# A change to a kernel

A Trainium2 kernel in Tile. Each change is traced through the code before it is run; then its result is given, and at the end why.

## The inputs

From the reference program:

~~~python
D_MODEL = 1024
BATCH = 1
SEQ = 512
DEPTH = 1
HEAD_DIM = 64
N_Q_HEADS = 16
N_KV_HEADS = 4
GROUP = N_Q_HEADS // N_KV_HEADS
ATTN_WIDTH = N_Q_HEADS * HEAD_DIM
KV_WIDTH = N_KV_HEADS * HEAD_DIM
WINDOW = 128
BLOCK = 128
CONV_CH = D_MODEL
CONV_WIDTH = 31
D_FF = 4 * D_MODEL
N_BUCKETS = 32
MAX_DISTANCE = 128
EPS = 1e-6
NEG = -1e30
Q_END = ATTN_WIDTH
K_END = Q_END + KV_WIDTH
V_END = K_END + KV_WIDTH
GLU_END = V_END + 2 * CONV_CH
IN_WIDTH = GLU_END + 2 * D_MODEL
kernel_name = "hybrid_swa_sink_conformer_gated_block"
_drawn_inputs = setup_inputs
def setup_inputs(seed: int = 0) -> dict:
    key = jax.random.key(seed)
    ks = jax.random.split(key, 20)
    f32 = jnp.float32
    def nrm(k, shape, scale):
        return jax.random.normal(k, shape, f32) * scale
    L = DEPTH
    return {
        "x": nrm(ks[0], (BATCH, SEQ, D_MODEL), 1.0),
        "norm_mix_g": 1.0 + nrm(ks[1], (L, D_MODEL), 0.02),
        "w_in": nrm(ks[2], (L, D_MODEL, IN_WIDTH), D_MODEL ** -0.5),
        "q_norm_g": 1.0 + nrm(ks[3], (L, HEAD_DIM), 0.02),
        "k_norm_g": 1.0 + nrm(ks[4], (L, HEAD_DIM), 0.02),
        "attn_sinks": nrm(ks[5], (L, N_Q_HEADS), 0.5),
        "rel_bias": nrm(ks[6], (N_BUCKETS, N_Q_HEADS), 0.5),
        "w_attn_o": nrm(ks[7], (L, ATTN_WIDTH, D_MODEL), ATTN_WIDTH ** -0.5),
        "w_dw": nrm(ks[8], (L, CONV_WIDTH, CONV_CH), CONV_WIDTH ** -0.5),
        "b_dw": nrm(ks[9], (L, CONV_CH), 0.02),
        "conv_ln_g": 1.0 + nrm(ks[10], (L, CONV_CH), 0.02),
        "conv_ln_b": nrm(ks[11], (L, CONV_CH), 0.02),
        "w_conv_out": nrm(ks[12], (L, CONV_CH, D_MODEL), CONV_CH ** -0.5),
        "w_out": nrm(ks[13], (L, D_MODEL, D_MODEL), D_MODEL ** -0.5),
        "norm_mlp_g": 1.0 + nrm(ks[14], (L, D_MODEL), 0.02),
        "w_ff1": nrm(ks[15], (L, D_MODEL, D_FF), D_MODEL ** -0.5),
        "w_ff2": nrm(ks[16], (L, D_FF, D_MODEL), D_FF ** -0.5),
    }
def setup_inputs(seed=0):
    import zlib
    import numpy as np
    out = dict(_drawn_inputs(seed))
    spreads = {}
    factors = {'norm_mix_g': 6.096,
     'q_norm_g': 8.0,
     'k_norm_g': 8.0,
     'attn_sinks': 41.795,
     'b_dw': 14.329,
     'conv_ln_g': 29.256,
     'conv_ln_b': 28.194,
     'norm_mlp_g': 8.787}
    for name, (base, spread) in spreads.items():
        noise = np.random.default_rng([zlib.crc32(name.encode()), seed]).standard_normal(out[name].shape)
        drawn = base * np.exp(spread * noise) if base else spread * noise
        out[name] = __import__('jax').numpy.asarray(drawn.astype(out[name].dtype))
    for name, factor in factors.items():
        out[name] = (out[name] * factor).astype(out[name].dtype)
    return out
~~~

## The kernel

This version passes the check below. Parts that the changes do not touch are left out, as marked.

~~~python
from contextlib import ExitStack
import concourse.bass as bass
import concourse.tile as tile
from concourse import mybir
from concourse.masks import make_identity
from concourse._compat import with_exitstack
F32 = mybir.dt.float32
F32R = mybir.dt.float32r
I32 = mybir.dt.int32
AF = mybir.ActivationFunctionType
ALU = mybir.AluOpType
AX = mybir.AxisListType
PSUM = bass.MemoryType.PSUM
DRAM = bass.MemoryType.DRAM
P = 128
S = 512
NT = 4
D = 1024
KD = 8
HD = 64
NQ = 16
NG = 4
GRP = 4
CW = 31
PAD = CW - 1
DFF = 4096
EPS = 1e-6
NEG = -1e30
Q_END = 1024
K_END = 1280
V_END = 1536
A_END = 2560
GLU_END = 3584
GA_END = 4608
UNIT0 = 42
END = 152
RATES = ((16, 1.0), (42, 1.7), (152, 1.3), (1e9, 1.8))
WARM = 18
EARLY = 3
ENG = mybir.EngineType
START_ENGINES = {ENG.PE, ENG.DVE, ENG.Activation, ENG.Pool}
SIDE = 4
LINE = 256
LEAD = 128
SROW = 264
RSQRT_MAGIC = float(0x5F3759DF)
# ... lines 47 to 69 left out
):
    nc = tc.nc
    ve, se, ge, pe = nc.vector, nc.scalar, nc.gpsimd, nc.tensor
    x = x[0]
    w_in, w_attn_o, w_conv_out = w_in[0], w_attn_o[0], w_conv_out[0]
    w_out, w_ff1, w_ff2 = w_out[0], w_ff1[0], w_ff2[0]
    lead = ctx.enter_context(tc.tile_pool(name="lead", bufs=1))
    lead.tile([P, LEAD // 4], F32, name="lead")
    wp = ctx.enter_context(tc.tile_pool(name="wp", bufs=3))
    keep = ctx.enter_context(tc.tile_pool(name="keep", bufs=1))
    sm = ctx.enter_context(tc.tile_pool(name="sm", bufs=2))
    sm.tile([P, LEAD // 4], F32, name="even", bufs=1)
    dr = ctx.enter_context(tc.tile_pool(name="dr", bufs=1, space=DRAM))
    ident = keep.tile([P, P], F32, name="ident")
    make_identity(nc, ident)
    ident_r = keep.tile([P, P], F32R, name="ident_r")
    ve.tensor_copy(ident_r, ident)
    ones = keep.tile([P, P], F32, name="ones")
    ge.memset(ones, 1.0 / D)
    def bc(ap, n):
        return ap.partition_broadcast(n)
    def whole_lines(pool, p, w, name, **kw):
        full = -(-4 * w // LINE) * LINE // 4
        return pool.tile([p, full], F32, name=name, **kw)[:, 0:w]
    def rsqrt(ms, w, tag):
        y = sm.tile([P, w], F32, name=f"y_{tag}", tag=f"y{w}")
        a = sm.tile([P, w], F32, name=f"a_{tag}", tag=f"a{w}")
        yi = y.bitcast(I32)
        ve.tensor_scalar(out=yi, in0=ms.bitcast(I32), scalar1=1, scalar2=None, op0=ALU.logical_shift_right)
        ve.tensor_scalar(out=yi, in0=yi, scalar1=-1.0, scalar2=RSQRT_MAGIC, op0=ALU.mult, op1=ALU.add)
        for _ in range(3):
            ve.tensor_tensor(out=a, in0=y, in1=y, op=ALU.mult)
            ve.scalar_tensor_tensor(out=a, in0=a, scalar=-0.5, in1=ms, op0=ALU.mult, op1=ALU.mult)
            ve.scalar_tensor_tensor(out=y, in0=a, scalar=1.5, in1=y, op0=ALU.add, op1=ALU.mult)
        return y
# ... lines 105 to 107 left out
    def rsqrt_root(y, ms, w, tag):
        a = sm.tile([P, w], F32, name=f"a_{tag}", tag=f"a{w}")
        ve.reciprocal(y, y)
        ve.tensor_tensor(out=a, in0=y, in1=y, op=ALU.mult)
        ve.scalar_tensor_tensor(out=a, in0=a, scalar=-0.5, in1=ms, op0=ALU.mult, op1=ALU.mult)
        ve.scalar_tensor_tensor(out=y, in0=a, scalar=1.5, in1=y, op0=ALU.add, op1=ALU.mult)
        return y
    def rsqrt_pool(ss, n, w, tag):
        ms = sm.tile([P, w], F32, name=f"ms_{tag}", tag=f"ms{w}")
        y = sm.tile([P, w], F32, name=f"y_{tag}", tag=f"y{w}")
        a = sm.tile([P, w], F32, name=f"a_{tag}", tag=f"a{w}")
        yi = y.bitcast(I32)
        ge.tensor_scalar(out=ms, in0=ss, scalar1=1.0 / n, scalar2=EPS, op0=ALU.mult, op1=ALU.add)
        ge.tensor_scalar(out=yi, in0=ms.bitcast(I32), scalar1=-0.5, scalar2=RSQRT_MAGIC, op0=ALU.mult, op1=ALU.add)
# ... lines 122 to 127 left out
    def mean_eps(ss, n, w, tag):
        ms = sm.tile([P, w], F32, name=f"ms_{tag}", tag=f"ms{w}")
        ve.tensor_scalar(out=ms, in0=ss, scalar1=1.0 / n, scalar2=EPS, op0=ALU.mult, op1=ALU.add)
        return ms
    def split(raw_ap, shape, name, lo_eng, hi_fn=se.copy):
        wh = wp.tile(shape, F32R, name=f"wh_{name}", tag="wh")
        wl = wp.tile(shape, F32R, name=f"wl_{name}", tag="wl")
        hi_fn(wh, raw_ap)
        lo_eng.tensor_tensor(out=wl, in0=raw_ap, in1=wh.bitcast(F32), op=ALU.subtract)
        return wh, wl
    def stationary_tiles(w, c0, n_tiles, name, lo_eng=None):
        for ch in range(n_tiles // 2):
            raw = wp.tile([P, KD, 256], F32, name=f"raw_{name}_{ch}", tag="raw", bufs=2)
            cols = slice(c0 + ch * 256, c0 + ch * 256 + 256)
            for kh in range(2):
                nc.sync.dma_start(
                    raw[:, 4 * kh:4 * kh + 4, :],
                    w[512 * kh:512 * kh + 512, cols].rearrange("(k p) c -> p k c", p=P),
                )
            for j in range(2):
                yield split(raw[:, :, j * P:(j + 1) * P], [P, KD, P], f"{name}_{ch}_{j}", lo_eng or ge)
    def moving_pieces(w, r0, nk, c0, width, name, lo_eng=None):
        kk = 1024 // width
        for ch in range(nk // (2 * kk)):
            raw = wp.tile([P, 2 * kk, width], F32, name=f"rawm_{name}_{ch}", tag="raw", bufs=2)
            for j in range(2):
                r = r0 + (ch * 2 + j) * kk * P
                nc.sync.dma_start(
                    raw[:, j * kk:(j + 1) * kk, :],
                    w[r:r + kk * P, c0:c0 + width].rearrange("(k p) c -> p k c", p=P),
                )
            for j in range(2):
                yield split(raw[:, j * kk:(j + 1) * kk, :], [P, kk, width], f"{name}_{ch}_{j}", lo_eng or ge)
    def mm_T(ps, wh, wl, ah, al, cols=slice(0, S), nk=KD):
        for k in range(nk):
            pe.matmul(ps, wh[:, k, :], ah[:, k, cols], start=(k == 0), stop=False)
            pe.matmul(ps, wh[:, k, :], al[:, k, cols], start=False, stop=False)
            pe.matmul(ps, wl[:, k, :], ah[:, k, cols], start=False, stop=(k == nk - 1))
    def mm_M(ps, ah, al, wh, wl, first, last):
        pe.matmul(ps, ah, wh, start=first, stop=False)
        pe.matmul(ps, ah, wl, start=False, stop=False)
        pe.matmul(ps, al, wh, start=False, stop=last)
    def transpose_split(ps_pool, src, dst_h, dst_l, t, tag, pt="tr"):
        for half in range(2):
            tp = ps_pool.tile([P, 4, P], F32, name=f"tp_{tag}_{half}", tag=pt)
            for j in range(4):
                k = half * 4 + j
                pe.transpose(tp[:, j, :], src[half][:, j * P:(j + 1) * P], ident)
            hs = dst_h[:, half * 4:half * 4 + 4, t * P:(t + 1) * P]
            se.copy(hs, tp)
            ve.tensor_tensor(out=dst_l[:, half * 4:half * 4 + 4, t * P:(t + 1) * P],
                             in0=tp, in1=hs.bitcast(F32), op=ALU.subtract)
    gp = ExitStack()
    gpool = gp.enter_context(tc.tile_pool(name="gpool", bufs=1))
    p1, p2, pps = ExitStack(), ExitStack(), ExitStack()
    att = p1.enter_context(tc.tile_pool(name="att", bufs=1))
    aux = ctx.enter_context(tc.tile_pool(name="aux", bufs=2, space=PSUM))
    ps1 = pps.enter_context(tc.tile_pool(name="ps1", bufs=2, space=PSUM))
    warm = ps1.tile([P, P], F32, name="warm", tag="s")
    for _ in range(WARM):
        pe.matmul(warm, ident, ident, start=True, stop=True)
    def load_x(t):
        xt_t = keep.tile([P, D], F32, name=f"x_{t}", tag="at", bufs=4)
        nc.sync.dma_start(xt_t, x[t * P:(t + 1) * P, :])
        return xt_t
    def load_kv(raw, c0, kh):
        nc.sync.dma_start(raw[:, 4 * kh:4 * kh + 4, :],
                          w_in[512 * kh:512 * kh + 512, c0:c0 + 256].rearrange("(k p) c -> p k c", p=P))
    xt = [load_x(0)]
    gmix = att.tile([P, D], F32, name="gmix", tag="pt", bufs=3)
    kw_raw = wp.tile([P, KD, 256], F32, name="raw_k", tag="raw", bufs=2)
# ... lines 199 to 202 left out
    vw_raw = wp.tile([P, KD, 256], F32, name="raw_v", tag="raw", bufs=2)
# ... lines 204 to 206 left out
    rows = att.tile([P, D], F32, name="rows", tag="qraw", bufs=2)
    rb_sink = whole_lines(keep, P, LINE // 4, "rb_sink")
    rb = rb_sink[0:32, 16:16 + NQ]
    oh = sm.tile([32, P], F32, name="oh", tag="osb", bufs=1)
    gq = keep.tile([P, HD], F32, name="gq")
    gk = keep.tile([P, HD], F32, name="gk")
# ... lines 213 to 215 left out
    nc.sync.dma_start(nsink, bc(attn_sinks[0], P))
    nc.sync.dma_start(rows[0:CW, :], w_dw[0])
    nc.sync.dma_start(rows[CW:CW + 1, :], b_dw)
    nc.sync.dma_start(rows[CW + 1:CW + 2, :], conv_ln_g)
    nc.sync.dma_start(rows[CW + 2:CW + 3, :], conv_ln_b)
    nc.sync.dma_start(rb, rel_bias)
    nc.sync.dma_start(oh, onehot)
    uTh = keep.tile([P, KD, S], F32R, name="uTh", tag="act", bufs=2)
    uTl = keep.tile([P, KD, S], F32R, name="uTl", tag="act", bufs=2)
    kTh = gpool.tile([P, NG, S], F32R, name="kTh", tag="kT", bufs=2)
    kTl = gpool.tile([P, NG, S], F32R, name="kTl", tag="kT", bufs=2)
    vv = att.tile([P, NT, NG, 2 * HD], F32R, name="vv")
    kraw = att.tile([P, NT, 256], F32, name="kraw", tag="s4", bufs=2)
    ssk = sm.tile([P, 16], F32, name="ssk", tag="ss16")
    kw = [gpool.tile([P, KD, 256], F32R, name=f"kw{i}", tag="gate", bufs=2) for i in range(2)]
    def heads_raw(ps, raw, ss, t):
        se.copy(raw[:, t, :], ps)
        sq = sm.tile([P, 256], F32, name="sq", tag="sq", bufs=1)
        se.activation(sq, ps, AF.Square)
        return lambda: ve.tensor_reduce(out=ss[:, 4 * t:4 * t + 4], in_=sq.rearrange("p (h d) -> p h d", d=HD),
                                        axis=AX.X, op=ALU.add)
    def proj_token(ps, t, pieces):
        kk = pieces[0][0].shape[1]
        for k in range(KD):
            wh, wl = pieces[k // kk]
            mm_M(ps, uTh[:, k, t * P:(t + 1) * P], uTl[:, k, t * P:(t + 1) * P],
                 wh[:, k % kk, :], wl[:, k % kk, :], k == 0, k == KD - 1)
    us = {}
    def x_square(t, ss):
        us[t] = att.tile([P, D], F32, name=f"u_{t}", tag="pt", bufs=3)
        se.activation(us[t], xt[t], AF.Square, accum_out=ss)
        se.activation(root[t], ss, AF.Sqrt, scale=1.0 / D, bias=epsc)
    def x_scale(t, rs):
        ve.scalar_tensor_tensor(out=us[t], in0=xt[t], scalar=rs, in1=gmix, op0=ALU.mult, op1=ALU.mult)
    def x_trans(t):
        transpose_split(ps1, (us[t][:, 0:S], us[t][:, S:D]), uTh, uTl, t, f"u{t}")
    def hi_lo(dst, raw, j, hi_fn, lo_eng):
        ks = slice(4 * j, 4 * j + 4)
        hi_fn(dst[0][:, ks, :], raw[:, ks, :])
        return lambda: lo_eng.tensor_tensor(out=dst[1][:, ks, :], in0=raw[:, ks, :],
                                            in1=dst[0][:, ks, :].bitcast(F32), op=ALU.subtract)
    def tok_proj(t, w, name):
        ps = ps1.tile([P, 256], F32, name=f"ps_{name}_{t}", tag="mm")
        for k in range(KD):
            ah, al = uTh[:, k, t * P:(t + 1) * P], uTl[:, k, t * P:(t + 1) * P]
            pe.matmul(ps, ah, w[0][:, k, :], start=(k == 0), stop=False)
            pe.matmul(ps, al, w[0][:, k, :], start=False, stop=False)
        yield
        for k in range(KD):
            pe.matmul(ps, uTh[:, k, t * P:(t + 1) * P], w[1][:, k, :], start=False, stop=(k == KD - 1))
        yield ps
    def k_proj(t):
        *_, ps = tok_proj(t, kw, "k")
        return heads_raw(ps, kraw, ssk, t)
    def v_proj(t):
        steps = tok_proj(t, vw, "v")
        next(steps)
        yield
        pv = next(steps).rearrange("p (g d) -> p g d", d=HD)
        vh = vv[:, t, :, 0:HD]
        se.copy(vh, pv)
        yield
        ve.tensor_tensor(out=vv[:, t, :, HD:2 * HD], in0=pv, in1=vh.bitcast(F32), op=ALU.subtract)
        yield
    vw = [att.tile([P, KD, 256], F32R, name=f"vw{i}", tag="qT", bufs=2) for i in range(2)]
    ss0 = sm.tile([P, 1], F32, name="ss0", tag="ss1")
    ss1 = sm.tile([P, 1], F32, name="ss1", tag="ss1")
    ss2 = sm.tile([P, 2], F32, name="ss2")
    roots = sm.tile([P, NT], F32, name="roots")
    root = [roots[:, t:t + 1] for t in range(NT)]
    events = []
    def at(pos, fn, *args):
        events.append((pos, len(events), fn, args))
    NR = CW + 3
    wcol = whole_lines(keep, P, KD * NR, "wcol").rearrange("p (k n) -> p k n", n=NR)
    lnh = eps_ln[:, 16:16 + KD * 2].rearrange("p (k n) -> p k n", n=2)
    rel = att.tile([NQ, 3 * P], F32, name="rel", tag="bias")
    rel_d = dr.tile([NQ, 3 * P], F32, name="rel_d")
    def columns():
        wc_ps = ps1.tile([P, KD, NR], F32, name="wc_ps", tag="s")
        for k in range(KD):
            pe.transpose(wc_ps[:, k, :], rows[0:NR, k * P:(k + 1) * P], ident[0:NR, 0:NR])
        rel_ps = ps1.tile([P, P], F32, name="rel_ps", tag="s")
        pe.matmul(rel_ps[0:NQ, :], rb, oh, start=True, stop=True)
        ve.memset(rel, NEG)
        ve.tensor_copy(wcol, wc_ps)
        ve.tensor_scalar(out=wcol[:, :, 0:CW], in0=wc_ps[:, :, 0:CW], scalar1=0.5, scalar2=None, op0=ALU.mult)
        ve.tensor_scalar(out=lnh, in0=wc_ps[:, :, CW + 1:CW + 3], scalar1=0.5, scalar2=None, op0=ALU.mult)
        ve.tensor_copy(rel[:, P:2 * P], rel_ps[0:NQ, :])
        nc.sync.dma_start(rel_d, rel)
    def rep(ap, n):
        return ap.unsqueeze(2).to_broadcast([P, 16, n])
    biases = {}
    def load_bias(g):
        b = biases[g] = att.tile([P, GRP, 2 * P], F32, name=f"bias_{g}", tag="bias")
        nc.sync.dma_start(b, bass.AP(tensor=rel_d.tensor, offset=rel_d.offset + g * GRP * 3 * P,
                                     ap=[[1, P], [3 * P, GRP], [1, 2 * P]]))
    k2 = {}
    k3 = kraw.rearrange("p t (g d) -> p (t g) d", d=HD)
    def k_norm():
        ve.scalar_tensor_tensor(out=gk, in0=gk, scalar=HD ** -0.5, in1=gq, op0=ALU.mult, op1=ALU.mult)
        ve.tensor_scalar(out=nsink, in0=nsink, scalar1=-1.0, scalar2=None, op0=ALU.mult)
        rk = rsqrt(mean_eps(ssk, HD, 16, "k"), 16, "k")
        ve.tensor_tensor(out=k3, in0=k3, in1=rep(rk, HD), op=ALU.mult)
        ve.tensor_tensor(out=k3, in0=k3, in1=gk.unsqueeze(1).to_broadcast([P, 16, HD]), op=ALU.mult)
    def k_hi(j):
        if j == 0:
            k2["h"] = att.tile([P, 16, 2, HD], F32R, name="k2h", tag="qs")
            k2["l"] = gpool.tile([P, 16, 2, HD], F32R, name="k2l", tag="gate", bufs=2)
        se.copy(k2["h"][:, :, j, :], k3)
    def k_lo(j):
        ge.tensor_tensor(out=k2["l"][:, :, j, :], in0=k3, in1=k2["h"][:, :, j, :].bitcast(F32), op=ALU.subtract)
    def k_stage(nm, dst, g):
        tp = ps1.tile([P, S], F32R, name=f"ktp_{nm}{g}", tag="tr")
        for t in range(NT):
            pe.transpose(tp[:, t * P:(t + 1) * P],
                         k2[nm][:, t * NG + g].rearrange("p a d -> p (a d)"), ident_r)
        se.copy(dst[:, g, :], tp.bitcast(F32))
# ... lines 334 to 342 left out
    T_SHAPE, Q_SHAPE = [P, KD, P], [P, 4, 256]
    uses = []
    chunks = []
    pieces = {}
    def chunk(name, w, c0):
        chunks.append((name, w, c0))
        return len(chunks) - 1
    def use(ch, j, shape, b0, b1):
        uses.append((ch, j, shape, b0, b1))
        return len(uses) - 1
    raws = {}
    def load(ch):
        name, w, c0 = chunks[ch]
        raw = raws[ch] = wp.tile([P, KD, 256], F32, name=f"raw_{name}", tag="raw", bufs=2)
        for kh in range(2):
            nc.sync.dma_start(raw[:, 4 * kh:4 * kh + 4, :],
                              w[512 * kh:512 * kh + 512, c0:c0 + 256].rearrange("(k p) c -> p k c", p=P))
    def piece_of(u):
        ch, j, shape, _, _ = uses[u]
        return raws[ch][:, :, j * P:(j + 1) * P] if shape is T_SHAPE else raws[ch][:, 4 * j:4 * j + 4, :]
    def split_hi(u):
        ch, j, shape, _, _ = uses[u]
        n = f"{chunks[ch][0]}_{j}"
        pieces[u] = (wp.tile(shape, F32R, name=f"wh_{n}", tag="wh"), wp.tile(shape, F32R, name=f"wl_{n}", tag="wl"))
        se.copy(pieces[u][0], piece_of(u))
    def split_lo(u):
        ge.tensor_tensor(out=pieces[u][1], in0=piece_of(u), in1=pieces[u][0].bitcast(F32), op=ALU.subtract)
    pool_of = {"mm": ps1}
    def T_tile(u, b, name, ah, al, evac, *args, late=0.2):
        cell = {}
        def step(i):
            if i == 0:
                cell["ps"] = pool_of["mm"].tile([P, S], F32, name=f"ps_{name}", tag="mm")
            ps, (wh, wl) = cell["ps"], pieces[u]
            if b == WO:
                for k in range(4 * (i % 2), 4 * (i % 2) + 4):
                    if i < 2:
                        pe.matmul(ps, wh[:, k, :], ah(k), start=(k == 0), stop=False)
                        pe.matmul(ps, wl[:, k, :], ah(k), start=False, stop=False)
                    else:
                        pe.matmul(ps, wh[:, k, :], al(k), start=False, stop=(k == KD - 1))
                return
            for k in (2 * i, 2 * i + 1):
                pe.matmul(ps, wh[:, k, :], ah(k), start=(k == 0), stop=False)
                pe.matmul(ps, wh[:, k, :], al(k), start=False, stop=False)
                pe.matmul(ps, wl[:, k, :], ah(k), start=False, stop=(k == KD - 1))
        for i in range(4):
            at(b + i, step, i)
        at(b + 4 + late, lambda: evac(cell["ps"], *args))
    def u_h(k):
        return uTh[:, k, :]
    def u_l(k):
        return uTl[:, k, :]
    hh = [None] * KD
    ready = [0] * KD
    cps, side = {}, {}
    csum = gpool.tile([P, S], F32, name="csum")
    def glu_gate(ps, ct):
        h = hh[ct] = gpool.tile([P, PAD + S], F32, name=f"h_{ct}", tag="h", bufs=KD)
        ge.memset(h[:, 0:PAD], 0.0)
        se.activation(h[:, PAD:], ps, AF.Tanh, scale=0.5)
    def glu_value(ps, ct):
        h = hh[ct]
        ve.scalar_tensor_tensor(out=h[:, PAD:], in0=h[:, PAD:], scalar=1.0, in1=ps, op0=ALU.add, op1=ALU.mult)
    attnT = [None] * NG
    qTs, state = {}, {}
    def q_step(g, us_, t, i):
        if i == 0:
            if t == 0:
                state["qraw", g] = att.tile([P, NT, 256], F32, name=f"qraw_{g}", tag="qraw", bufs=2)
                state["ssq", g] = sm.tile([P, 16], F32, name=f"ssq_{g}", tag="ss16")
            state["ps"] = ps1.tile([P, 256], F32, name=f"ps_q{g}_{t}", tag="mm")
        ps = state["ps"]
        for k in range(4 * i, 4 * i + 4):
            wh, wl = pieces[us_[k // 4]]
            mm_M(ps, uTh[:, k, t * P:(t + 1) * P], uTl[:, k, t * P:(t + 1) * P],
                 wh[:, k % 4, :], wl[:, k % 4, :], k == 0, k == KD - 1)
        if i == 1:
            state["sum", g, t] = heads_raw(ps, state["qraw", g], state["ssq", g], t)
    def q_sum(g, t):
        state["sum", g, t]()
    def q_root(g):
        state["rq", g] = rsqrt_pool(state["ssq", g], HD, 16, f"q{g}")
    def q_scale(g):
        q3 = state["qraw", g].rearrange("p t (h d) -> p (t h) d", d=HD)
        ge.tensor_tensor(out=q3, in0=q3, in1=rep(state["rq", g], HD), op=ALU.mult)
    def q_hi(g):
        qs = att.tile([P, 16, 2, HD], F32R, name=f"qs_{g}", tag="qs")
        qTs[g] = [qs, None]
        se.copy(qs[:, :, 0, :], state["qraw", g].rearrange("p t (h d) -> p (t h) d", d=HD))
    def q_lo(g):
        qs = qTs[g][0]
        ge.tensor_tensor(out=qs[:, :, 1, :], in0=state["qraw", g].rearrange("p t (h d) -> p (t h) d", d=HD),
                         in1=qs[:, :, 0, :].bitcast(F32), op=ALU.subtract)
    def q_stage(g, h):
        qs = qTs[g][0]
        if h == 0:
            qTs[g][1] = att.tile([P, GRP, NT, P], F32R, name=f"qT_{g}", tag="qT", bufs=2)
        tp = ps1.tile([P, NT, P], F32R, name=f"qtp_{g}{h}", tag="tr")
        for t in range(NT):
            pe.transpose(tp[:, t, :], qs[:, t * GRP + h].rearrange("p a d -> p (a d)"), ident_r)
        se.copy(qTs[g][1][:, h], tp.bitcast(F32)[:, :, ::-1])
    ta, tcv = [], []
    def gate_tiles(name, tag, res):
        tiles = [gpool.tile([P, NG, S], F32, name=f"{name}_{i}", tag=tag, bufs=2) for i in range(2)]
        res += [tiles[m // 4][:, m % 4, :] for m in range(KD)]
    def gate(ps, res, m):
        se.activation(res[m], ps, AF.Tanh, scale=0.5)
    b = 0
    def glu_pair(c):
        nonlocal b
        cg, ca = chunk(f"g{c}", w_in, A_END + 256 * c), chunk(f"a{c}", w_in, V_END + 256 * c)
        for j in range(2):
            ct = 2 * c + j
            T_tile(use(cg, j, T_SHAPE, b, b + 4), b, f"g_{ct}", u_h, u_l, glu_gate, ct)
            T_tile(use(ca, j, T_SHAPE, b + 4, b + 8), b + 4, f"a_{ct}", u_h, u_l, glu_value, ct)
            ready[ct] = b + 8.5
            b += 8
    def q_group(g):
        nonlocal b
        cq = chunk(f"q{g}", w_in, 256 * g)
        us_ = [use(cq, j, Q_SHAPE, b, b + 8) for j in range(2)]
        for t in range(NT):
            for i in range(2):
                at(b + 2 * t + i, q_step, g, us_, t, i)
            at(b + 2 * t + 2.8, q_sum, g, t)
        b += 8
        at(b + 1.5, q_root, g)
        at(b + 1.6, q_scale, g)
        p = max(b + 5.5, 24 * (g - 1) + 42.2)
        at(p, q_hi, g)
        at(p + 1.2, q_lo, g)
    for part in ((glu_pair, 0), (q_group, 0), (q_group, 1), (glu_pair, 1), (q_group, 2), (glu_pair, 2), (q_group, 3),
                 (glu_pair, 3)):
        part[0](part[1])
    for name, c0, tag, res in (("ta", GLU_END, "gate", ta), ("tc", GA_END, "kT", tcv)):
        at(b + 3.9, gate_tiles, name, tag, res)
        for m in range(0, KD, 2):
            cw = chunk(f"{name}{m // 2}", w_in, c0 + P * m)
            for j in range(2):
                T_tile(use(cw, j, T_SHAPE, b, b + 4), b, f"{name}_{m + j}", u_h, u_l, gate, res, m + j)
                b += 4
    aTh, mT = {}, {}
    def wo_evac(ps, m):
        ve.scalar_tensor_tensor(out=ta[m], in0=ta[m], scalar=1.0, in1=ps, op0=ALU.add, op1=ALU.mult)
    def wc_evac(ps, m):
        ve.scalar_tensor_tensor(out=ps, in0=tcv[m], scalar=1.0, in1=ps, op0=ALU.add, op1=ALU.mult)
        ve.tensor_tensor(out=ps, in0=ta[m], in1=ps, op=ALU.add)
        se.activation(mT["h"][:, m, :], ps, AF.Copy, scale=0.5)
        ve.scalar_tensor_tensor(out=mT["l"][:, m, :], in0=ps, scalar=0.5, in1=mT["h"][:, m, :].bitcast(F32),
                                op0=ALU.mult, op1=ALU.subtract)
    def a_h(k):
        return aTh["t"][:, k, :]
    def a_l(k):
        return aTh["l"][:, k, :]
    def s_h(k):
        return lnv["sTh"][:, k, :]
    def s_l(k):
        return lnv["sTl"][:, k, :]
    lnv = {}
    WO, WC = b, b + 4 * KD
    for name, w, ah, al, evac in (("wo", w_attn_o, a_h, a_l, wo_evac), ("wc", w_conv_out, s_h, s_l, wc_evac)):
        for m in range(0, KD, 2):
            cw = chunk(f"{name}{m // 2}", w, P * m)
            for j in range(2):
                T_tile(use(cw, j, T_SHAPE, b, b + 4), b, f"{name}_{m + j}", ah, al, evac, m + j)
                b += 4
    last_of = {}
    for u, (ch, j, _, b0, b1) in enumerate(uses):
        if u >= 3:
            at(uses[u - 3][4] + 0.25, split_hi, u)
            at(uses[u - 3][4] + 0.4, split_lo, u)
            last_of[ch] = uses[u - 3][4] + 0.45
        else:
            last_of[ch] = -3
    for ch in range(2, len(chunks)):
        at(last_of[ch - 2], load, ch)
    def sink(g, t):
        nm = f"{g}{t}"
        state[g, t] = (att.tile([P, GRP, SROW], F32, name=f"s_{nm}", tag="s4", bufs=2),
                       sm.tile([P, GRP], F32, name=f"negm_{nm}", tag="negm"),
                       sm.tile([P, GRP], F32, name=f"l_{nm}", tag="l4"),
                       sm.tile([P, GRP], F32, name=f"r_{nm}", tag="r4"), [None, None])
        se.copy(state[g, t][0][:, :, 2 * P], nsink[:, GRP * g:GRP * g + GRP])
    def score(g, t, hp):
        lo = P if t == 0 else 0
        qT = qTs[g][1]
        sp = state[g, t][4][hp] = ps1.tile([P, 2, 2 * P], F32, name=f"sp_{g}{t}{hp}", tag="s")
        for j in range(2):
            h = 2 * hp + j
            c0, c1 = (t - 1) * P + lo, (t + 1) * P
            pe.matmul(sp[:, j, lo:], qT[:, h, t, :], kTh[:, g, c0:c1], start=True, stop=False)
            pe.matmul(sp[:, j, lo:], qT[:, h, t, :], kTl[:, g, c0:c1], start=False, stop=True)
    def score_max(g, t, hp):
        lo = P if t == 0 else 0
        s4, negm, _, _, sps = state[g, t]
        for j in range(2):
            h = 2 * hp + j
            ve.tensor_tensor_reduce(out=s4[:, h, lo:2 * P], in0=sps[hp][:, j, lo:], in1=biases[g][:, h, lo:],
                                    scale=-1.0, scalar=nsink[:, GRP * g + h:GRP * g + h + 1],
                                    op0=ALU.add, op1=ALU.min, accum_out=negm[:, h:h + 1])
    def score_exp(g, t, hp):
        lo = P if t == 0 else 0
        s4, negm, l4, _, _ = state[g, t]
        for h in (2 * hp, 2 * hp + 1):
            se.activation(s4[:, h, lo:2 * P + 1], s4[:, h, lo:2 * P + 1], AF.Exp, bias=negm[:, h:h + 1], scale=-1.0,
                          accum_out=l4[:, h:h + 1])
    def score_root(g, t):
        ve.reciprocal(state[g, t][3], state[g, t][2])
    def score_norm(g, t):
        lo = P if t == 0 else 0
        s4, _, _, r4, _ = state[g, t]
        ge.tensor_tensor(out=s4[:, :, lo:2 * P], in0=s4[:, :, lo:2 * P],
                         in1=r4.unsqueeze(2).to_broadcast([P, GRP, 2 * P - lo]), op=ALU.mult)
    def prob(g, t, kb):
        if kb == (t == 0):
            state["p", g, t] = tuple(att.tile([P, 2, S], F32R, name=f"pT{n}_{g}{t}", tag="pt", bufs=3) for n in "hl")
        tp = state["tp", g, t, kb] = ps1.tile([P, S], F32, name=f"ptp_{g}{t}{kb}", tag="tr")
        for h in range(GRP):
            pe.transpose(tp[:, h * P:(h + 1) * P], state[g, t][0][:, h, kb * P:(kb + 1) * P], ident)
    def prob_hi(g, t, kb):
        se.copy(state["p", g, t][0][:, kb, :], state["tp", g, t, kb])
    def prob_lo(g, t, kb):
        pTh, pTl = state["p", g, t]
        ve.tensor_tensor(out=pTl[:, kb, :], in0=state["tp", g, t, kb], in1=pTh[:, kb, :].bitcast(F32),
                         op=ALU.subtract)
    def value(g, t):
        pTh, pTl = state["p", g, t]
        op = state["op", g, t] = ps1.tile([P, GRP // 2, 2, P], F32, name=f"op_{g}{t}", tag="tr")
        opf = op.rearrange("p a b q -> p (a b q)")
        for kb in range(t == 0, 2):
            pe.matmul(opf, vv[:, t - 1 + kb, g, :], pTh[:, kb, :], start=(kb == (t == 0)), stop=False)
        for kb in range(t == 0, 2):
            pe.matmul(opf, vv[:, t - 1 + kb, g, :], pTl[:, kb, :], start=False, stop=(kb == 1))
    def value_low(g, t):
        osb = state["osb", g, t] = sm.tile([HD, GRP // 2, 2, P], F32, name=f"osb_{g}{t}", tag="osb", bufs=1)
        se.copy(osb, state["op", g, t][HD:P])
    def value_sum(g, t):
        if t == 0:
            attnT[g] = keep.tile([P, 2, S], F32, name=f"attnT_{g}", tag="at", bufs=4)
        op, osb = state["op", g, t], state["osb", g, t]
        for par in range(2):
            ve.tensor_tensor(out=attnT[g][par * HD:(par + 1) * HD, :, t * P:(t + 1) * P],
                             in0=op[0:HD, :, par, ::-1], in1=osb[:, :, par, ::-1], op=ALU.add)
    for g in range(NG):
        if g:
            at(24 * g + 40.3, load_bias, g)
        for h, p in enumerate((34.5, 35.6, 40.5, 41.6) if g else (38.5, 39.5, 40.5, 41.6)):
            at(24 * g + p, q_stage, g, h)
        for t in range(NT):
            u0 = UNIT0 + 6 * (NT * g + t)
            at(u0 + 1.9, sink, g, t)
            for hp in range(2):
                at(u0 + 2.1 + hp, score, g, t, hp)
                at(u0 + 2.7 + hp, score_max, g, t, hp)
                at(u0 + 3.2 + hp, score_exp, g, t, hp)
            at(u0 + 4.9, score_root, g, t)
            at(u0 + 5.0, score_norm, g, t)
            for kb in range(t == 0, 2):
                at(u0 + 12.1 + kb, prob, g, t, kb)
                at(u0 + 12.5 + kb, prob_hi, g, t, kb)
                at(u0 + 12.8 + kb, prob_lo, g, t, kb)
            at(u0 + 15.4, value, g, t)
            at(u0 + 16.1, value_low, g, t)
            at(u0 + 16.4, value_sum, g, t)
    def tap_src(ct, j):
        return hh[ct][:, j:j + S], wcol[:, ct, j:j + 1]
    def side_tap(ct, j):
        src, w = tap_src(ct, j)
        if j == 0:
            side[ct] = gpool.tile([P, S], F32, name=f"side_{ct}", tag="side", bufs=3)
            se.activation(side[ct], src, AF.Identity, scale=w)
        else:
            tap = gpool.tile([P, S], F32, name=f"tap_{ct}_{j}", tag="tap", bufs=2)
            se.activation(tap, src, AF.Identity, scale=w)
            ge.tensor_tensor(out=side[ct], in0=side[ct], in1=tap, op=ALU.add)
    def conv_tap(ct, j):
        src, w = tap_src(ct, j)
        if j == SIDE:
            cps[ct] = aux.tile([P, S], F32, name=f"cv_{ct}", tag="aux")
            ve.tensor_scalar(out=cps[ct], in0=src, scalar1=w, scalar2=None, op0=ALU.mult)
        else:
            ve.scalar_tensor_tensor(out=cps[ct], in0=src, scalar=w, in1=cps[ct], op0=ALU.mult, op1=ALU.add)
    def conv_end(ct):
        c, bias = cps[ct], wcol[:, ct, CW:CW + 1]
        ve.tensor_tensor(out=c, in0=side[ct], in1=c, op=ALU.add)
        if ct == 0:
            ve.tensor_scalar(out=csum, in0=c, scalar1=bias, scalar2=None, op0=ALU.add)
        else:
            ve.scalar_tensor_tensor(out=csum, in0=c, scalar=bias, in1=csum, op0=ALU.add, op1=ALU.add)
        if ct < 6:
            se.activation(hh[ct][:, 0:S], c, AF.Identity, bias=bias)
    def rate(pos):
        for end, r in RATES:
            if pos < end:
                return r
    left = {ct: list(range(SIDE, CW)) for ct in range(KD)}
    live, span, pos, turn = [], {}, ready[0], 0
    while any(left.values()):
        while len(live) < 2 and len(span) < KD and ready[len(span)] <= pos:
            live.append(len(span))
            span[live[-1]] = [pos, None]
        if live:
            ct = live[turn % len(live)]
            turn += 1
            at(pos, conv_tap, ct, left[ct].pop(0))
            if not left[ct]:
                span[ct][1] = pos
                at(pos + 0.02, conv_end, ct)
                live.remove(ct)
        pos += 1 / (rate(pos) if len(live) > 1 else min(rate(pos), 1.0))
    E = max(e for _, e in span.values())
    for ct in range(KD):
        s0, s1 = span[ct][0], span[ct][1] - 4
        for j in range(SIDE):
            at(s0 + (s1 - s0) * (j + 0.5) / SIDE, side_tap, ct, j)
    cc = [None] * KD
    def close_attention():
        p1.close()
        pps.close()
        pool_of["mm"] = ctx.enter_context(tc.tile_pool(name="psp", bufs=6, space=PSUM, reuse_waits="tile"))
        lnv["pool"] = p2.enter_context(tc.tile_pool(name="ln", bufs=1, reuse_waits="tile"))
        aTh["t"] = lnv["pool"].tile([P, KD, S], F32R, name="aTh")
        lnv["sTh"] = lnv["pool"].tile([P, KD, S], F32R, name="sTh")
        lnv["sTl"] = lnv["pool"].tile([P, KD, S], F32R, name="sTl")
        lnv["vsum"] = [lnv["pool"].tile([P, S], F32, name=f"vsum{i}") for i in range(2)]
    def a_hi(g):
        se.copy(aTh["t"][:, 2 * g:2 * g + 2, :], attnT[g])
    def a_lo(g):
        if g == 0:
            aTh["l"] = keep.tile([P, KD, S], F32R, name="aTl", tag="act", bufs=2)
        ve.tensor_tensor(out=aTh["l"][:, 2 * g:2 * g + 2, :], in0=attnT[g],
                         in1=aTh["t"][:, 2 * g:2 * g + 2, :].bitcast(F32), op=ALU.subtract)
    at(END - 0.01, close_attention)
    for g in range(NG):
        at(END + 0.3 + g, a_hi, g)
        at(WO + 0.1 + 0.5 * g, a_lo, g)
    def lt(name):
        return lnv["pool"].tile([P, S], F32, name=name, tag="lt", bufs=4)
    def mean():
        mu_ps = lnv["mu_ps"] = pool_of["mm"].tile([P, S], F32, name="mu_ps", tag="mm")
        pe.matmul(mu_ps, ones, csum, start=True, stop=True)
        lnv["mu"] = lt("mu")
        se.copy(lnv["mu"], mu_ps)
    def centre(ct):
        cc[ct] = hh[ct][:, 0:S]
        if ct < 6:
            ve.tensor_tensor(out=cc[ct], in0=cc[ct], in1=lnv["mu_ps"], op=ALU.subtract)
        else:
            ve.scalar_tensor_tensor(out=cc[ct], in0=cps[ct], scalar=wcol[:, ct, CW:CW + 1], in1=lnv["mu"],
                                    op0=ALU.add, op1=ALU.subtract)
    def square(ct):
        vs = lnv["vsum"][ct % 2]
        if ct >= 6:
            se.activation(vs, cc[ct], AF.Square)
        else:
            sq = lnv["sq", ct] = lt(f"lsq_{ct}")
            se.activation(sq, cc[ct], AF.Square)
    def square_sum(ct):
        vs = lnv["vsum"][ct % 2]
        (ge, ve)[ct % 2].tensor_tensor(out=vs, in0=vs, in1=lnv["sq", ct], op=ALU.add)
    def var():
        var_ps = aux.tile([P, NT], F32, name="var_ps", tag="aux")
        for t in range(NT):
            for i in range(2):
                pe.matmul(var_ps[:, t:t + 1], lnv["vsum"][i][:, t * P:(t + 1) * P], ones[:, 0:1],
                          start=(i == 0), stop=(i == 1))
        lnv["rv"] = rsqrt(mean_eps(var_ps, 1, NT, "ln"), NT, "ln")
    def spread():
        rv = lnv["rv"]
        rv_ps = aux.tile([P, NT, P], F32, name="rv_ps", tag="aux")
        for t in range(NT):
            pe.matmul(rv_ps[:, t, :], rv[:, t:t + 1].to_broadcast([P, P]), ident, start=True, stop=True)
        lnv["rvb"] = rv_ps.rearrange("p t q -> p (t q)")
    def scale(ct):
        ve.tensor_tensor(out=cc[ct], in0=cc[ct], in1=lnv["rvb"], op=ALU.mult)
    def silu_in(ct):
        tz = lt(f"tz_{ct}")
        y = pool_of["mm"].tile([P, S], F32, name=f"y_{ct}", tag="mm")
        lnv["y", ct] = (tz, y)
        se.activation(tz, cc[ct], AF.Tanh, scale=lnh[:, ct, 0:1], bias=lnh[:, ct, 1:2])
        se.activation(y, cc[ct], AF.Identity, scale=wcol[:, ct, CW + 1:CW + 2], bias=wcol[:, ct, CW + 2:CW + 3])
    def silu(ct):
        tz, y = lnv["y", ct]
        ve.scalar_tensor_tensor(out=y, in0=tz, scalar=1.0, in1=y, op0=ALU.add, op1=ALU.mult)
    def silu_hi(ct):
        se.activation(lnv["sTh"][:, ct, :], lnv["y", ct][1], AF.Copy, scale=0.5)
    def silu_lo(ct):
        ve.scalar_tensor_tensor(out=lnv["sTl"][:, ct, :], in0=lnv["y", ct][1], scalar=0.5,
                                in1=lnv["sTh"][:, ct, :].bitcast(F32), op0=ALU.mult, op1=ALU.subtract)
    at(E + 1.1, mean)
    for i, ct in enumerate((6, 7, 0, 1, 2, 3, 4, 5)):
# ... lines 735 to 740 left out
    for ct in range(KD):
# ... lines 742 to 747 left out
    def merge_tiles():
        for n in "hl":
            mT[n] = keep.tile([P, KD, S], F32R, name=f"mT{n}", tag="act", bufs=2)
    at(WC, merge_tiles)
    with tc.manual_schedule(engines=START_ENGINES):
        se.activation(roots[:, 0:1], epsc, AF.Sqrt)
        x_square(0, ss0)
        lo = hi_lo(kw, kw_raw, 0, se.copy, ge)
        lo()
        x_scale(0, rsqrt_root(root[0], mean_eps(ss0, D, 1, "x0"), 1, "x0"))
        lo = hi_lo(kw, kw_raw, 1, ve.tensor_copy, ge)
        lo()
        load(0)
        x_trans(0)
        x_square(1, ss1)
        vlo0 = hi_lo(vw, vw_raw, 0, se.copy, ge)
        vlo0()
        vlo1 = hi_lo(vw, vw_raw, 1, se.copy, ve)
        ksum = k_proj(0)
        x_scale(1, rsqrt_root(root[1], mean_eps(ss1, D, 1, "x1"), 1, "x1"))
        vlo1()
        load(1)
        x_square(2, ss2[:, 0:1])
        vp = v_proj(0)
# ... lines 772 to 801 left out
        for _ in v_proj(3):
            pass
        for _, _, fn, args in sorted(events, key=lambda e: e[:2]):
            fn(*args)
    psp = pool_of["mm"]
    mTh, mTl = mT["h"], mT["l"]
    p2.close()
    gp.close()
    ff = ctx.enter_context(tc.tile_pool(name="ff", bufs=1, reuse_waits="tile"))
    def row4k(name, dtype=F32):
        return ff.tile([P, D], dtype, name=name, tag="row", bufs=5)
    def quarter(name, dtype=F32):
        return ff.tile([P, 4, S], dtype, name=name, tag="quarter", bufs=4)
# ... lines 815 to 817 left out
    for t in range(NT):
        x1_t = keep.tile([P, D], F32, name=f"x1_{t}", tag="at", bufs=4)
        nc.sync.dma_start(x1_t, x[t * P:(t + 1) * P, :])
        x1.append(x1_t)
    x2Th = ff.tile([P, KD, S], F32R, name="x2Th")
    x2Tl = ff.tile([P, KD, S], F32R, name="x2Tl")
    def mm_rows(accs, pieces, ah, al, kk):
        n = len(pieces)
        for i in range(n):
            for j in range(kk):
                for t in range(NT):
                    k = i * kk + j
                    mm_M(accs[t], ah(k, t), al(k, t), pieces[i][0][:, j, :], pieces[i][1][:, j, :], k == 0,
                         k == n * kk - 1)
    ssm = whole_lines(ff, P, NT * 2, "ssm").rearrange("p (t h) -> p t h", h=2)
    def residual(t, half, acc):
        cols = slice(half * S, half * S + S)
        ve.tensor_tensor(out=x1[t][:, cols], in0=x1[t][:, cols], in1=acc, op=ALU.add)
        sq = row4k(f"fsq_{half}{t}")
        se.activation(sq[:, 0:S], x1[t][:, cols], AF.Square, accum_out=ssm[:, t, half:half + 1])
    def m_hi(k, t):
        return mTh[:, k, t * P:(t + 1) * P]
    def m_lo(k, t):
        return mTl[:, k, t * P:(t + 1) * P]
    accs = [psp.tile([P, S], F32, name=f"ps_wo0_{t}", tag="mm") for t in range(NT)]
# ... lines 843 to 847 left out
    for i in range(NT):
        raw = wp.tile([P, 2, S], F32, name=f"raw_wout1_{i}", tag="raw", bufs=2)
        nc.sync.dma_start(raw, w_out[i * 256:(i + 1) * 256, S:D].rearrange("(k p) c -> p k c", p=P))
        ks = slice(2 * (i % 2), 2 * (i % 2) + 2)
        wh, wl = wout_h[i // 2][:, ks, :], wout_l[i // 2][:, ks, :]
        se.copy(wh, raw)
        ge.tensor_tensor(out=wl, in0=raw, in1=wh.bitcast(F32), op=ALU.subtract)
    def x2_norm(t):
        ms = sm.tile([P, 1], F32, name=f"ms_m{t}", tag="ms1")
        ve.tensor_tensor(out=ms, in0=ssm[:, t, 0:1], in1=ssm[:, t, 1:2], op=ALU.add)
        rs = rsqrt(mean_eps(ms, D, 1, f"m{t}"), 1, f"m{t}")
        us[t] = row4k(f"u2_{t}")
        ve.scalar_tensor_tensor(out=us[t], in0=x1[t], scalar=rs, in1=gmlp, op0=ALU.mult, op1=ALU.mult)
    def x2_trans(t):
        transpose_split(aux, (us[t][:, 0:S], us[t][:, S:D]), x2Th, x2Tl, t, f"m{t}", "aux")
    for t in range(NT):
        acc = psp.tile([P, S], F32, name=f"ps_wo1_{t}", tag="mm")
# ... lines 865 to 872 left out
    def sub(out, a, b):
        ve.tensor_tensor(out=out, in0=a, in1=b, op=ALU.subtract)
    def pieces_of(src, name):
        for h in range(2):
            shape, n = [P, 2, S], f"{name}{h}"
            if h == 0:
                wh = wp.tile(shape, F32R, name=f"wh_{n}", tag="wh")
                wl = wp.tile(shape, F32R, name=f"wl_{n}", tag="wl")
            else:
                wh = ff.tile(shape, F32R, name=f"wh_{n}", tag="wh2", bufs=2)
                wl = ff.tile(shape, F32R, name=f"wl_{n}", tag="wl2", bufs=2)
# ... lines 884 to 887 left out
    PARTS, PT = 4, DFF // P // 4
    for part in range(PARTS):
        tag = f"f{part}"
        aS = [keep.tile([P, 4, 4, 256], F32R, name=f"aS{n}_{part}", tag="act", bufs=2) for n in "hl"]
        aE = [ff.tile([P, 4, 256], F32R, name=f"aE{n}_{part}", tag=f"aE{n}") for n in "hl"]
        aO = [ff.tile([P, 4, S], F32R, name=f"aO{n}_{part}", tag=f"aO{n}") for n in "hl"]
        rows_r = {}
        def hi_lo_of(dst, c, src):
            se.copy(dst[0][:, c], src)
            sub(dst[1][:, c], src, dst[0][:, c].bitcast(F32))
# ... lines 898 to 917 left out
        for m, (wh, wl) in enumerate(stationary_tiles(w_ff1, part * PT * P, PT, f"f1{part}", ve)):
            ps = psp.tile([P, S], F32, name=f"ps_f1{part}_{m}", tag="mm")
# ... lines 920 to 931 left out
        w2 = w_ff2[part * PT * P:(part + 1) * PT * P, :].rearrange("(c two p) n -> two p c n", two=2, p=P)
        def load(odd, half):
            b = quarter(f"b{odd}{half}_{part}")
            for h in range(2):
                nc.sync.dma_start(b[:, 2 * h:2 * h + 2, :], w2[odd][:, 2 * h:2 * h + 2, half * S:half * S + S])
            return b
        def a_of(src, i, t):
            cols = slice(t * P, t * P + P)
            if i is None:
                return lambda c: (src[0][:, c, cols], src[1][:, c, cols])
            return lambda c: (src[0][:, c, i, cols], src[1][:, c, i, cols])
        def product(a, pieces, banks, first, last, by_token=False):
            order = [(h, t) for h in range(2) for t in range(2)]
            if by_token:
# ... lines 946 to 958 left out
        def add(row, half, banks, store):
            cols = slice(half * S, half * S + S)
            for t in range(2):
                n = 2 * row + t
                ve.tensor_tensor(out=x1[n][:, cols], in0=x1[n][:, cols], in1=banks[t], op=ALU.add)
                if store and part == PARTS - 1:
                    nc.sync.dma_start(out[n * P:(n + 1) * P, cols], x1[n][:, cols])
        def two_banks(name):
            return [psp.tile([P, S], F32, name=f"ps_{name}{t}_{part}", tag="mm") for t in range(2)]
        def S_(i):
            return lambda t: a_of(aS, i, t)
        b11, b12, b22 = load(0, 0), load(0, 1), load(1, 1)
        X, Y = two_banks("x"), two_banks("y")
# ... lines 972 to 977 left out
        ve.tensor_tensor(out=tq, in0=tq, in1=b11, op=ALU.add)
# ... lines 979 to 988 left out
        Z = two_banks("z")
# ... lines 990 to 993 left out
_INS = ["x", "norm_mix_g", "w_in", "q_norm_g", "k_norm_g", "attn_sinks", "rel_bias", "w_attn_o", "w_dw", "b_dw",
        "conv_ln_g", "conv_ln_b", "w_conv_out", "w_out", "norm_mlp_g", "w_ff1", "w_ff2"]
_OUT = (S, D)
def _bucket_onehot():
    import math
    import numpy as np
    m = np.zeros((32, P), np.float32)
    for i in range(P):
        n = P - 1 - i
        b = n if n < 16 else min(16 + int(math.log(n / 16) / math.log(8) * 16), 31)
        m[b, i] = 1.0
    return m
def kernel(**inputs):
# ... lines 1007 to 1013 left out
    for name in _INS + ["onehot"]:
        a = _bucket_onehot() if name == "onehot" else _np.ascontiguousarray(inputs[name])
        arrays[f"in_{name}_dram"] = a
        args.append(nc.dram_tensor(f"in_{name}_dram", a.shape, _mybir.dt.from_np(a.dtype), kind="ExternalInput").ap())
    args.append(nc.dram_tensor("out_0_dram", _OUT, _mybir.dt.float32, kind="ExternalOutput").ap())
# ... lines 1019 to 1023 left out
~~~

## The check

Each version is built for the chip and then run in the instruction-level simulator with its race detector on. The run must end, and the outputs must be finite and agree with the reference within bounds. A version can fail by a data race, a semaphore race, a deadlock, NaN or inf, wrong values, a read of memory that it has not written, or a refusal by the build. The simulator fills memory that was never written with NaN and refuses most reads of bytes that still belong to an earlier tile. Tile gives a tile its slot at its first write; tiles of one tag take their slots in the order in which the code first writes them, while other ready work may be reordered; a deadlock over slots is found when the kernel is built.

## Change 1, to the kernel above

~~~diff
--- before.py
+++ after.py
@@ -353,7 +353,11 @@
     raws = {}
     def load(ch):
         name, w, c0 = chunks[ch]
-        raw = raws[ch] = wp.tile([P, KD, 256], F32, name=f"raw_{name}", tag="raw", bufs=2)
+        if name == "q1":
+            raw = att.tile([P, KD, 256], F32, name=f"raw_{name}", tag="qT", bufs=2)
+        else:
+            raw = wp.tile([P, KD, 256], F32, name=f"raw_{name}", tag="raw", bufs=2)
+        raws[ch] = raw
         for kh in range(2):
             nc.sync.dma_start(raw[:, 4 * kh:4 * kh + 4, :],
                               w[512 * kh:512 * kh + 512, c0:c0 + 256].rearrange("(k p) c -> p k c", p=P))
@@ -368,20 +372,26 @@
     def split_lo(u):
         ge.tensor_tensor(out=pieces[u][1], in0=piece_of(u), in1=pieces[u][0].bitcast(F32), op=ALU.subtract)
     pool_of = {"mm": ps1}
+    def wo_first(u0, u1, b):
+        ps = {}
+        def hi(m, u):
+            ps[m] = pool_of["mm"].tile([P, S], F32, name=f"ps_wo_{m}", tag="mm")
+            for k in range(KD):
+                for w in pieces[u]:
+                    pe.matmul(ps[m], w[:, k, :], a_h(k), start=(k == 0 and w is pieces[u][0]), stop=False)
+        def lo(m, u):
+            for k in range(KD):
+                pe.matmul(ps[m], pieces[u][0][:, k, :], a_l(k), start=False, stop=(k == KD - 1))
+        for m, u in ((0, u0), (1, u1)):
+            at(b + 3 * m, hi, m, u)
+            at(b + 6 + m, lo, m, u)
+            at(b + 7.2 + m, lambda m=m: wo_evac(ps[m], m))
     def T_tile(u, b, name, ah, al, evac, *args, late=0.2):
         cell = {}
         def step(i):
             if i == 0:
                 cell["ps"] = pool_of["mm"].tile([P, S], F32, name=f"ps_{name}", tag="mm")
             ps, (wh, wl) = cell["ps"], pieces[u]
-            if b == WO:
-                for k in range(4 * (i % 2), 4 * (i % 2) + 4):
-                    if i < 2:
-                        pe.matmul(ps, wh[:, k, :], ah(k), start=(k == 0), stop=False)
-                        pe.matmul(ps, wl[:, k, :], ah(k), start=False, stop=False)
-                    else:
-                        pe.matmul(ps, wh[:, k, :], al(k), start=False, stop=(k == KD - 1))
-                return
             for k in (2 * i, 2 * i + 1):
                 pe.matmul(ps, wh[:, k, :], ah(k), start=(k == 0), stop=False)
                 pe.matmul(ps, wh[:, k, :], al(k), start=False, stop=False)
@@ -449,15 +459,17 @@
     def gate(ps, res, m):
         se.activation(res[m], ps, AF.Tanh, scale=0.5)
     b = 0
-    def glu_pair(c):
+    glu_chunks = {}
+    def glu_tile(ct):
         nonlocal b
-        cg, ca = chunk(f"g{c}", w_in, A_END + 256 * c), chunk(f"a{c}", w_in, V_END + 256 * c)
-        for j in range(2):
-            ct = 2 * c + j
-            T_tile(use(cg, j, T_SHAPE, b, b + 4), b, f"g_{ct}", u_h, u_l, glu_gate, ct)
-            T_tile(use(ca, j, T_SHAPE, b + 4, b + 8), b + 4, f"a_{ct}", u_h, u_l, glu_value, ct)
-            ready[ct] = b + 8.5
-            b += 8
+        c, j = ct // 2, ct % 2
+        if j == 0:
+            glu_chunks[c] = (chunk(f"g{c}", w_in, A_END + 256 * c), chunk(f"a{c}", w_in, V_END + 256 * c))
+        cg, ca = glu_chunks[c]
+        T_tile(use(cg, j, T_SHAPE, b, b + 4), b, f"g_{ct}", u_h, u_l, glu_gate, ct)
+        T_tile(use(ca, j, T_SHAPE, b + 4, b + 8), b + 4, f"a_{ct}", u_h, u_l, glu_value, ct)
+        ready[ct] = b + 8.5
+        b += 8
     def q_group(g):
         nonlocal b
         cq = chunk(f"q{g}", w_in, 256 * g)
@@ -472,9 +484,8 @@
         p = max(b + 5.5, 24 * (g - 1) + 42.2)
         at(p, q_hi, g)
         at(p + 1.2, q_lo, g)
-    for part in ((glu_pair, 0), (q_group, 0), (q_group, 1), (glu_pair, 1), (q_group, 2), (glu_pair, 2), (q_group, 3),
-                 (glu_pair, 3)):
-        part[0](part[1])
+    for part in "h0 h1 q0 h2 q1 h3 q2 h4 h5 q3 h6 h7".split():
+        (glu_tile if part[0] == "h" else q_group)(int(part[1]))
     for name, c0, tag, res in (("ta", GLU_END, "gate", ta), ("tc", GA_END, "kT", tcv)):
         at(b + 3.9, gate_tiles, name, tag, res)
         for m in range(0, KD, 2):
@@ -504,6 +515,10 @@
     for name, w, ah, al, evac in (("wo", w_attn_o, a_h, a_l, wo_evac), ("wc", w_conv_out, s_h, s_l, wc_evac)):
         for m in range(0, KD, 2):
             cw = chunk(f"{name}{m // 2}", w, P * m)
+            if b == WO:
+                wo_first(use(cw, 0, T_SHAPE, b, b + 7), use(cw, 1, T_SHAPE, b + 3, b + 8), b)
+                b += 8
+                continue
             for j in range(2):
                 T_tile(use(cw, j, T_SHAPE, b, b + 4), b, f"{name}_{m + j}", ah, al, evac, m + j)
                 b += 4
@@ -515,8 +530,10 @@
             last_of[ch] = uses[u - 3][4] + 0.45
         else:
             last_of[ch] = -3
-    for ch in range(2, len(chunks)):
-        at(last_of[ch - 2], load, ch)
+    ring = [ch for ch in range(len(chunks)) if chunks[ch][0] != "q1"]
+    for before, ch in zip(ring, ring[2:]):
+        at(last_of[before], load, ch)
+    at(0.2, load, [ch for ch in range(len(chunks)) if chunks[ch][0] == "q1"][0])
     def sink(g, t):
         nm = f"{g}{t}"
         state[g, t] = (att.tile([P, GRP, SROW], F32, name=f"s_{nm}", tag="s4", bufs=2),
@@ -630,16 +647,16 @@
             ve.tensor_scalar(out=csum, in0=c, scalar1=bias, scalar2=None, op0=ALU.add)
         else:
             ve.scalar_tensor_tensor(out=csum, in0=c, scalar=bias, in1=csum, op0=ALU.add, op1=ALU.add)
-        if ct < 6:
-            se.activation(hh[ct][:, 0:S], c, AF.Identity, bias=bias)
+    def conv_keep(ct):
+        se.activation(hh[ct][:, 0:S], cps[ct], AF.Identity, bias=wcol[:, ct, CW:CW + 1])
     def rate(pos):
         for end, r in RATES:
             if pos < end:
                 return r
     left = {ct: list(range(SIDE, CW)) for ct in range(KD)}
-    live, span, pos, turn = [], {}, ready[0], 0
+    live, span, pos, turn, hold = [], {}, ready[0], 0, 0
     while any(left.values()):
-        while len(live) < 2 and len(span) < KD and ready[len(span)] <= pos:
+        while len(live) < 2 and len(span) < KD and max(hold, ready[len(span)]) <= pos:
             live.append(len(span))
             span[live[-1]] = [pos, None]
         if live:
@@ -649,6 +666,9 @@
             if not left[ct]:
                 span[ct][1] = pos
                 at(pos + 0.02, conv_end, ct)
+                if ct < 6:
+                    at(pos + 1.5, conv_keep, ct)
+                hold = pos + 1.6
                 live.remove(ct)
         pos += 1 / (rate(pos) if len(live) > 1 else min(rate(pos), 1.0))
     E = max(e for _, e in span.values())
@@ -696,11 +716,11 @@
         if ct >= 6:
             se.activation(vs, cc[ct], AF.Square)
         else:
-            sq = lnv["sq", ct] = lt(f"lsq_{ct}")
+            sq = lnv["sq", ct] = pool_of["mm"].tile([P, S], F32, name=f"lsq_{ct}", tag="mm")
             se.activation(sq, cc[ct], AF.Square)
     def square_sum(ct):
         vs = lnv["vsum"][ct % 2]
-        (ge, ve)[ct % 2].tensor_tensor(out=vs, in0=vs, in1=lnv["sq", ct], op=ALU.add)
+        ve.tensor_tensor(out=vs, in0=vs, in1=lnv["sq", ct], op=ALU.add)
     def var():
         var_ps = aux.tile([P, NT], F32, name="var_ps", tag="aux")
         for t in range(NT):
~~~

### Trace

1. The diff, hunk by hunk.
 - `load`: chunk `q1` lands in `att`, tag `qT` (bufs 2), instead of `wp`, tag `raw`.
 - `wo_first`: new. Two `mm` PSUM tiles are open at once, with the `a_h` products first and the `a_l` products later. The `b == WO` branch of `T_tile` goes.
 - `glu_tile`: one channel tile per call instead of a pair; the part order becomes h0 h1 q0 h2 q1 h3 q2 h4 h5 q3 h6 h7.
 - WO loop: the first chunk goes through `wo_first`, with use spans (b, b+7) and (b+3, b+8).
 - `ring`: loads pair over every chunk except `q1`; `q1` loads at 0.2.
 - `conv_keep`: split off `conv_end`, placed at pos+1.5; `hold = pos + 1.6` gates the next channel tile (`aux`, bufs 2).
 - `square`/`square_sum`: `lsq` moves from `lt` (SBUF) to `mm` (PSUM); all sums run on `ve`.

2. Positions and uses. h0 takes 0-8 (u0, u1), h1 8-16 (u2, u3), q0 16-24 (u4, u5), h2 24-32 (u6, u7), q1 32-40 (u8, u9), h3 40-48 (u10, u11), q2 48-56 (u12, u13), h4 and h5 56-72 (u14..u17), q3 72-80 (u18, u19), h6 and h7 80-96 (u20..u23). ta takes 96-128 and tc 128-160, so WO=160 and WC=192, as before. u0..u3 are the same as with `glu_pair(0)`, so the start code finds the same first pieces.

3. Do `wh`/`wl` (bufs 3) still rotate safely? `at(uses[u - 3][4] + 0.25, split_hi, u)`: u7 and u8 split at 24.25, after u4 and u5 were last read at 23. u9 splits at 28.25, after u6 (24..27). u11 and u12 split at 40.25, after u8 and u9 (32..39). Each split precedes its use: u8 at 24.25 for 32, u11 at 40.25 for 44, u15 at 56.25 for 60, u21 at 80.25 for 84. The positions stay monotone in u, so this holds.

4. Raw loads. `last_of`: g0 -3, a0 4.45, q0 12.45, g1 32.45, a1 40.45, q2 44.45, g2 56.45, a2 60.45, q3 68.45, g3 80.45. Ring loads: q0 at -3, g1 4.45, a1 12.45, q2 32.45, g2 40.45, a2 44.45, q3 56.45, g3 60.45, a3 68.45, ta0 80.45. First splits: g1 16.25, a1 24.25, q2 40.25, g2 48.25, a2 56.25, q3 64.25, g3 72.25, a3 80.25, ta0 88.25. Every load comes first, and each comes after the last split of the chunk two back in the ring. Skipping `q1` is right, since it takes no `raw` slot.

5. `q1` in tag `qT`. The size is 8*256*4 = 8192 bytes; `vw0`/`vw1` are 8192 and `qT_g` is 4*4*128*4 = 8192, so no growth. First-write order: vw0, vw1, raw_q1 (0.2), qT_0 (38.5), qT_1 (58.5). raw_q1 needs a `vw` slot; `for _ in v_proj(3)` is emitted before all events and needs nothing from this load, so the DMA waits and goes on. Its reads end at 28.4 (u9 lo). qT_0 takes the other `vw` slot. qT_1 takes a free one at 58.5. `piece_of` slices `raws[ch]`, which is assigned before the DMAs. No cycle appears.

6. Later q timing. `q_hi(1)` is at max(45.5, 42.2)=45.5. Tag `qs` has one slot: `q_stage(0, 3)` is at 41.6, so it is free. `q_lo(1)` at 46.7 precedes `q_stage(1, 0)` at 58.5. g=2: 66.2 after 65.6. g=3: 90.2 after 89.6. `qraw` (bufs 2): qraw_2 is written at 49, while qraw_0 was last read at 30.7; qraw_3 at 73, qraw_1 last read at 46.7. Single-slot `sq`: q_sum at b+2t+2.8, next Square at b+2t+3. PSUM `mm` (2) at the h/q borders: a_1 is evacuated at 16.2 and the second q tile starts at 18. All close.

7. `wo_first`. u40 splits at 152.25 (u37 ends 152), u41 at 156.25; `hi` runs at 160 and 163, `lo` at 166 and 167, `wo_evac` at 167.2 and 168.2. u42 splits at 160.25 into u39's slot, u43 at 167.25 after `lo(0)` at 166, u44 at 168.25 after `lo(1)`. Do the values match? `hi` gives wh*ah and wl*ah, `lo` gives wh*al: the same three products as `T_tile`. `start=(k == 0 and w is pieces[u][0])` is true once, `stop` once at the end.

8. Two open groups: each [P,512] F32 tile is 2 KiB. The Trainium skill's PSUM page says that a starting matmul clears written bits over its own 2 KiB bank; the banks differ, so neither group loses its sum. `aTh` is filled by 155.3. `a_lo` at 160.1..161.6 precedes `lo` at 166; `aTl` takes a `uTh`/`uTl` slot whose last PE readers, the tc steps, end at 159. `lambda m=m` binds m, and `b == WO` holds only for the first chunk.

9. Conv and `aux`. Can a third `cps` be written while its slot waits for a `conv_keep` behind it? ct0 runs alone from 8.5, with ct1 from 16.5, and ends near 39; keep is near 40.4, and ct2 may start only at or after `hold`, near 40.5. `max(hold, ready[...]) <= pos` uses the same pos, so keep always sorts before the new first write. Later ends: ct1 about 50, ct2 81, ct3 92, ct4 123, ct5 134, ct6 162, ct7 about 170. The earlier tile of a live pair always ends first, so ct7 (about 136.5) takes ct5's slot after keep at about 136, while `cps[6]` stays.

10. Is `hh[ct][:, 0:S]` overwritten too early? The taps of ct come before `conv_end`, the side taps end before `span - 4`, and keep is later still on ACT. `centre` follows `mean` at E+1.1; keep(5) is near 136. `side` (bufs 3) serves at most two live tiles.

11. One cross-engine wait near 132 deserves a check: the first tc Tanh (132.2, ACT) takes a `kT` slot read by `score(3, 3)` at 134.1 and 135.1 on PE. PE before that needs tr slots freed by 130.4, s slots freed by `score_max(3, 2)` at 129.7, and tc_1's mm slot freed at 128.2. None lies behind the Tanh. The moved keeps fall near 124.8 and 136; the ct6 start near 125.3 needs only the former. No loop forms.

12. `lsq` in PSUM. The Trainium skill's PSUM page bars GpSimd from PSUM and allows VectorE one PSUM tensor input; `square_sum` now runs on `ve` with `vs` in SBUF and `lsq` in PSUM, writing SBUF. ACT writes F32 there, a 4-byte dtype. `psp` has 6 slots; `mu_ps`, a wo tile or two and a few `lsq` share them. The positions of `square` and `square_sum` are left out (735 to 740). `vsum` is seeded by ct 6 and 7 first in the printed order.

13. E rises from about 167 to about 170, as each hold costs a fraction of a step. Whether all `silu_lo` still sort before the wc steps at 192..195 depends on left-out lines 742 to 747; nothing printed shows a crossing.

14. Weighing: no printed line gives a fault. The riskiest new access is the reuse of an `aux` slot after the delayed `conv_keep`, closed by `hold = pos + 1.6` against `pos + 1.5`. What remains is the unseen silu placement after the later E, and the pressure on `psp`. The forecast is a pass.

Verdict before the run: it passes the check (chance of passing: 78 in 100).

### Result

The version passed the check.

## Why change 1 passed

A near version deadlocked:

~~~text
DeadlockException: Deadlock detected!
Tile bias_1_1679 (needed by I-1680, InstDMACopy from kernel.py::311) is waiting for a slot of tag 'bias' of pool 'att' (bufs=1); all of that tag's slots are held by bias_0_563.
Tile raw_g2_1167 (needed by I-1168, InstDMACopy from kernel.py::362) is waiting for a slot of tag 'raw' of pool 'wp' (bufs=2); all of that tag's slots are held by raw_a1_681, raw_q2_1014.
Tile cv_2_1124 (needed by I-1125, InstTensorScalarPtr from kernel.py::640) is waiting for a slot of tag 'aux' of pool 'aux' (bufs=2); all of that tag's slots are held by cv_0_630, cv_1_754.
[cut]
~~~

From that version to this one:

~~~diff
--- before.py
+++ after.py
@@ -655,7 +655,7 @@
                 return r
     left = {ct: list(range(SIDE, CW)) for ct in range(KD)}
-    live, span, pos, turn = [], {}, ready[0], 0
+    live, span, pos, turn, hold = [], {}, ready[0], 0, 0
     while any(left.values()):
-        while len(live) < 2 and len(span) < KD and ready[len(span)] <= pos:
+        while len(live) < 2 and len(span) < KD and max(hold, ready[len(span)]) <= pos:
             live.append(len(span))
             span[live[-1]] = [pos, None]
@@ -668,5 +668,6 @@
                 at(pos + 0.02, conv_end, ct)
                 if ct < 6:
-                    at(pos + 2.5, conv_keep, ct)
+                    at(pos + 1.5, conv_keep, ct)
+                hold = pos + 1.6
                 live.remove(ct)
         pos += 1 / (rate(pos) if len(live) > 1 else min(rate(pos), 1.0))
~~~

The delicate place is the two-slot `aux` tag. `conv_keep` reads `cps[ct]` at pos+1.5, while `conv_tap` for a later tile first writes a new `cv` tile on the Vector queue. `hold = pos + 1.6` with `max(hold, ready[len(span)]) <= pos` makes that write sort after the keep. By recount ct0 ends at 37.7, its keep stands at 39.2, and ct2 joins at 39.7, with its first tap at 40.3.

The near version had no hold and kept at pos+2.5, so ct2 started at 38.7 and the keep of ct0 stood at 40.2. Its message says the same: `cv_2` waits while `cv_0` and `cv_1` hold both slots.

The cycle likely closes through `sq` (bufs=1). `q_sum` of group 1, token 2 sits at 38.8 on the Vector queue, behind the blocked write. The next Square, at 39 on the Scalar queue, needs that `sq` slot and stands ahead of the keep. The message is cut and does not print this link. The `bias_1` and `raw_g2` waits are likely consequences.

The kernel before the change was protected by copying the `cv` tile into `hh` inside `conv_end`, at pos+0.02. The deciding rule, that a first write waits for a slot, comes from the message.

On a chip. No chip run of this version is shown, and a pass in the simulator leaves that open.

The trace in hindsight. Step 9 decided it, rightly, by the hold. Its figures slip: "ends near 39" is 37.7; "near 40.4" is 39.2; the hold is 39.3, not "near 40.5", and ct2 joins at 39.7; "ct2 81" is 79.4, "ct4 123" is 121.9, "ct6 162" is 160.9. Step 11: "near 124.8" is 123.4, and "near 125.3" is 123.9. Step 13: "from about 167" is 168.5, rising to 169.9. Step 9's "ct5 134" is 134.6. The trace's ends for ct2, ct4, ct5 and ct6 fit the kernel before the change (81.1, 123.1, 134.1 and 161.5), with its other `ready` positions, not this version; no order changes. Steps 12 and 13 rested on left-out lines for the `square` and `silu` positions; the pass settles both in the simulator.

To carry over. When a last read of a slot-limited tile is moved later in a position-sorted schedule, check that the next first write of that tag sorts after it, and look for in-order queues that tie the two together.
